# A change to a kernel

A Trainium2 kernel in Tile. Each change is traced through the code before it is run; then its result is given, and at the end why.

## The inputs

From the reference program:

~~~python
D_MODEL = 1024
BATCH = 1
SEQ = 1024
DEPTH = 2
HEAD_DIM = 64
POOL_WIDTH = D_MODEL // 4
POOL_WINDOWS = (2, 4, 8, 16)
N_POOL_GROUPS = len(POOL_WINDOWS)
POOL_GC = POOL_WIDTH // N_POOL_GROUPS
ATTN_WIDTH = D_MODEL - POOL_WIDTH
N_ATTN_HEADS = ATTN_WIDTH // HEAD_DIM
DIL_PATTERNS = ((128, 1), (512, 4), (2048, 16))
HEADS_PER_PATTERN = N_ATTN_HEADS // len(DIL_PATTERNS)
ROT_DIM = HEAD_DIM // 4
ROPE_THETA = 500000.0
BLK = 128
D_FF = 4 * D_MODEL
PLE_DIM = 256
EPS = 1e-6
kernel_name = "hybrid_pool_dilated_attn_block"
_drawn_inputs = setup_inputs
def setup_inputs(seed: int = 0) -> dict:
    key = jax.random.key(seed)
    ks = jax.random.split(key, 16)
    f32 = jnp.float32
    n_in = POOL_WIDTH + 3 * ATTN_WIDTH
    return {
        "x": jax.random.normal(ks[0], (BATCH, SEQ, D_MODEL), f32),
        "p": jax.random.normal(ks[1], (DEPTH, BATCH, SEQ, PLE_DIM), f32),
        "positions": jnp.broadcast_to(jnp.arange(SEQ, dtype=jnp.int32), (BATCH, SEQ)),
        "norm1": 1.0 + 0.02 * jax.random.normal(ks[2], (DEPTH, D_MODEL), f32),
        "w_in": jax.random.normal(ks[3], (DEPTH, D_MODEL, n_in), f32) * D_MODEL ** -0.5,
        "pool_w": jax.random.normal(ks[4], (DEPTH, N_POOL_GROUPS, POOL_GC, POOL_GC), f32) * POOL_GC ** -0.5,
        "pool_scale": 1.0 + 0.02 * jax.random.normal(ks[5], (DEPTH, POOL_WIDTH), f32),
        "w_out": jax.random.normal(ks[6], (DEPTH, POOL_WIDTH + ATTN_WIDTH, D_MODEL), f32) * (POOL_WIDTH + ATTN_WIDTH) ** -0.5,
        "norm2": 1.0 + 0.02 * jax.random.normal(ks[7], (DEPTH, D_MODEL), f32),
        "w_up": jax.random.normal(ks[8], (DEPTH, D_MODEL, D_FF), f32) * D_MODEL ** -0.5,
        "w_down": jax.random.normal(ks[9], (DEPTH, D_FF, D_MODEL), f32) * D_FF ** -0.5,
        "norm3": 1.0 + 0.02 * jax.random.normal(ks[10], (DEPTH, D_MODEL), f32),
        "w_gate": jax.random.normal(ks[11], (DEPTH, D_MODEL, D_MODEL), f32) * D_MODEL ** -0.5,
        "w_ple": jax.random.normal(ks[12], (DEPTH, PLE_DIM, D_MODEL), f32) * PLE_DIM ** -0.5,
        "final_norm": 1.0 + 0.02 * jax.random.normal(ks[13], (D_MODEL,), f32),
    }
def setup_inputs(seed=0):
    import zlib
    import numpy as np
    out = dict(_drawn_inputs(seed))
    spreads = {}
    factors = {'norm1': 5.388,
     'pool_scale': 5.692,
     'norm3': 200.0,
     'final_norm': 20.915,
     'norm2': 8.0,
     'p': 4.846,
     'w_gate': 6.936,
     'w_ple': 4.843}
    for name, (base, spread) in spreads.items():
        noise = np.random.default_rng([zlib.crc32(name.encode()), seed]).standard_normal(out[name].shape)
        drawn = base * np.exp(spread * noise) if base else spread * noise
        out[name] = __import__('jax').numpy.asarray(drawn.astype(out[name].dtype))
    for name, factor in factors.items():
        out[name] = (out[name] * factor).astype(out[name].dtype)
    return out
~~~

## The kernel

This version passes the check below. Parts that the changes do not touch are left out, as marked.

~~~python
import heapq
import math
import numpy as np
import concourse.bass as bass
import concourse.tile as tile
from concourse import mybir
F32 = mybir.dt.float32
F32R = mybir.dt.float32r
I32 = mybir.dt.int32
AF = mybir.ActivationFunctionType
OP = mybir.AluOpType
S = 1024
D = 1024
NK = D // 128
DEPTH = 2
# ... lines 16 to 21 left out
C_ID = 0
C_MASK = (128, 384, 640)
C_INVF, C_SGN, C_ROT, C_NROT, C_INVW, C_CNT = 768, 769, 770, 771, 772, 774
C_ALL = 774 + 32
G_N1, G_N2, G_N3, G_FIN, G_PS, G_ALL = 0, 16, 32, 48, 56, 60
# ... lines 27 to 52 left out
class Clock:
    def __init__(self):
        self.now = 0.0
        self.heap = []
        self.n = 0
        self.waiting = set()
    def at(self, delay, fn):
        self.n += 1
        heapq.heappush(self.heap, (self.now + delay, self.n, fn))
    def tick(self, ns):
# ... lines 63 to 74 stand in the diff
    def until(self, done):
        while not done():
            heapq.heappop(self.heap)[2]()
def body(nc, tc, pools, A, out):
    sb, small, ps, dr = pools
    ck = Clock()
    def blk(name, dt=F32, shape=(128, 1024)):
        return sb.tile(list(shape), dt, name=name, tag="b")
    def bank(name, tag, shape=(128, 512)):
        return ps.tile(list(shape), F32, name=name, tag=tag)
    def f(t):
        return t.bitcast(F32)
    def hs(hf):
        return slice(hf * 512, hf * 512 + 512)
    cst = small.tile([128, C_ALL], F32, name="cst", bufs=1)
    ident = cst[:, C_ID:C_ID + 128]
    xt = [blk(f"x{t}") for t in range(8)]
    xr = A["x"].rearrange("b (j r) d -> r (b j) d", r=8)
    nc.sync.dma_start(out=cst[:, :128], in_=A["consts"][:, :128])
    for t in range(4):
        nc.sync.dma_start(out=xt[t], in_=xr[t])
    pos_i = small.tile([1, S], I32, name="pos_i", bufs=1)
    nc.scalar.dma_start(out=pos_i, in_=A["positions"])
    nc.scalar.dma_start(out=cst[:, C_INVF:], in_=A["consts"][:, C_INVF:])
    grow = small.tile([G_ALL, 128], F32, name="grow", bufs=1)
    for nm, off, n in (("norm1", G_N1, 16), ("norm2", G_N2, 16), ("norm3", G_N3, 16),
                       ("pool_scale", G_PS, 4)):
        nc.scalar.dma_start(out=grow[off:off + n], in_=A[nm].rearrange("l (k p) -> (l k) p", p=128))
    nc.scalar.dma_start(out=grow[G_FIN:G_FIN + 8],
                        in_=A["final_norm"].rearrange("(k p) -> k p", p=128))
# ... lines 105 to 111 stand in the diff
                i = self.loaded
                self.raw[i] = []
                for src, k0, nk, c0, ncol, gain in self.groups[i]:
                    t = blk(f"{self.name}r{i}", F32, (128, nk, ncol))
                    nc.sync.dma_start(out=t, in_=src[k0 * 128:(k0 + nk) * 128, c0:c0 + ncol]
# ... lines 117 to 139 stand in the diff
            self.begun = i + 1
# ... lines 141 to 162 stand in the diff
        wi, wo, wu, wd, wg = (A[n][L] for n in ("w_in", "w_out", "w_up", "w_down", "w_gate"))
        g1 = G_N1 + 8 * L
# ... lines 165 to 186 left out
    WP = Weights(pgroups, "wp")
# ... lines 188 to 193 left out
    gt = small.tile([128, G_ALL], F32, name="gt", bufs=1)
# ... lines 195 to 198 left out
    def cc(c):
        return cst[:, c:c + 1]
    def rotary():
        row = small.tile([1, 128], F32, name="row", bufs=1)
        nc.vector.memset(row, 1.0)
        posf = small.tile([1, S], F32, name="posf", bufs=1)
        nc.vector.tensor_copy(posf.rearrange("p (r j) -> p r j", r=8),
                              pos_i.rearrange("p (j r) -> p r j", r=8))
        ang = blk("ang")
        for hf in range(2):
            p = bank("posb", "s")
            nc.tensor.matmul(p, row, posf[:, hs(hf)], start=True, stop=True)
            nc.vector.tensor_scalar(ang[:, hs(hf)], p, cc(C_INVF), None, op0=OP.mult)
# ... lines 212 to 224 left out
        nc.scalar.activation(sn, ang, AF.Sin, scale=cc(C_SGN))
# ... lines 226 to 232 left out
    class Norm:
# ... lines 234 to 239 left out
        def add(self, src, hf):
            if self.sq is None:
                self.sq = blk(f"sq_{self.name}")
            if self.first[hf]:
                self.first[hf] = False
                nc.scalar.activation(self.sq[:, hs(hf)], src, AF.Square)
# ... lines 246 to 251 stand in the diff
            if p is None:
                p = bank(f"ss_{self.name}", "o")
# ... lines 254 to 265 stand in the diff
            nc.vector.tensor_scalar(q, q, -0.5, 1.5, op0=OP.mult, op1=OP.add)
            nc.vector.tensor_tensor(r, r, q, op=OP.mult)
            self.rt = r
        def bcast(self):
            self.bc = blk(f"rs_{self.name}")
            for hf in range(2):
                p = bank(f"rb_{self.name}{hf}", "e")
                for i in range(4):
# ... lines 274 to 279 stand in the diff
            for fn in self.pend:
                fn()
            self.pend = []
        def later(self, fn):
            if self.ready:
                fn()
            else:
                self.pend.append(fn)
# ... lines 288 to 309 stand in the diff
        return blk(name + "H", F32R), blk(name + "L", F32R)
    def products(p, w, rhs, cols, first=True, last=True):
        n = len(w)
        for i in range(n):
            (wh, wl), (h, l) = w[i], rhs[i]
            ck.need((id(h), cols.start // 512))
            nc.tensor.matmul(p, wh, h[:, cols], start=first and i == 0, stop=False)
            nc.tensor.matmul(p, wh, l[:, cols], start=False, stop=False)
            nc.tensor.matmul(p, wl, h[:, cols], start=False, stop=last and i == n - 1)
            ck.tick(650.0)
    def wk(w, ks, c0=0):
        h, l = w[0]
        return [(h[:, k, c0:c0 + 128], l[:, k, c0:c0 + 128]) for k in ks]
    norm = Norm("a0")
    hT = [pair(f"h0_{m}") for m in range(8)]
    rot = rotary()
    next(rot)
    ssq = small.tile([128, 8], F32, name="ssq", bufs=1)
    def x_sq(t):
        j = blk("xsq")
        nc.scalar.activation(j, xt[t], AF.Square, accum_out=ssq[:, t:t + 1])
    def x_turn(hf, m, tag):
        p = bank(f"xp{hf}{m}", tag)
# ... lines 333 to 347 stand in the diff
    ck.at(9500.0, lambda: tabs.extend(next(rot)))
    ck.at(9000.0, lambda: nc.scalar.dma_start(out=cst[:, 128:C_INVF], in_=A["consts"][:, 128:C_INVF]))
    def layer(L, hT, norm, tabs):
        last = L == DEPTH - 1
        st_d = dr.tile([2, S, 8], F32, name=f"st_d{L}")
        ml = [small.tile([128, 8, 8], F32, name=f"ml{g}_{L}", tag=f"ml{g}", bufs=1)
              for g in range(3)]
        mlp = [small.tile([128, 8, 8], F32, name=f"mlp{g}_{L}", tag=f"mlp{g}", bufs=1)
# ... lines 356 to 366 left out
        def scaled_tables():
            c, s = blk(f"c{L}"), blk(f"s{L}")
            nc.vector.tensor_tensor(c, tabs[0], norm.bc, op=OP.mult)
# ... lines 370 to 378 stand in the diff
            if g == 1:
                return t.rearrange("p (l b s a) -> p s l b a", l=4, b=2, s=2)[:, hf]
            return t[:, hs(hf)]
        def from_half(a, g):
            if g == 0:
                return a.rearrange("p (r n a) -> p r n a", r=4, n=8)
            if g == 1:
                return a.rearrange("p (l b a) -> p l b a", l=4, b=2)
            return a
        def rot_evac(p, dst, g, hf):
            t = blk("rot")
            a, b = t[:, :512], t[:, 512:]
# ... lines 391 to 400 stand in the diff
                norm.room()
                p = bank(f"in{L}", "mm")
                products(p, wk(w, range(8)), hT, hs(hf))
# ... lines 404 to 410 stand in the diff
                    for m in range(2):
                        if len(ws) <= m:
                            ws.append(W.next())
                        norm.room()
# ... lines 415 to 421 left out
        oT = {}
        vdone = set()
        def vok(g, n, p):
            return ((2, n) if g == 2 else (g, p, n // 4)) in vdone
        def in_v(g):
            vs = []
            for m in range(2):
                vt = blk(f"vt{g}{m}_{L}")
                v = blk(f"v{g}{m}_{L}", F32, (128, 8, 128))
                def evac(p, hf, vt=vt):
                    nc.vector.tensor_tensor(to_group(vt, g, hf), from_half(p, g),
                                            from_half(norm.bc[:, hs(hf)], g), op=OP.mult)
                in_tile(evac)
                vs.append(v)
                def turn(b, vt=vt, v=v, m=m):
                    p = bank(f"vp{g}_{L}", "e", (128, 4, 128))
# ... lines 438 to 554 stand in the diff
            r = slice(rows, 128)
            if d < 8:
                eng.tensor_tensor(dst[r, d * 128:], src[r, d * 128:], src[r, :1024 - d * 128], op=OP.add)
            w = dst[r, :d * 128].rearrange("p (r j) -> p r j", r=d)
# ... lines 559 to 562 left out
        sums = {}
# ... lines 564 to 576 left out
        def mix_out(m):
            u = us[m]
            y = blk(f"py{m}")
            for i in range(2):
                r = slice(64 * i, 64 * i + 64)
                s = sums[m][i]
                nc.vector.scalar_tensor_tensor(y[r], s[r], cst[r, C_INVW + m:C_INVW + m + 1], u[r],
                                               op0=OP.mult, op1=OP.subtract)
                def head(t):
                    return t[r].rearrange("p (r j) -> p r j", r=8)[:, :, 0:2]
                ct = cst[r, C_CNT + 16 * m:C_CNT + 16 * m + 16].rearrange("p (r j) -> p r j", r=8)
# ... lines 588 to 610 stand in the diff
            nc.vector.tensor_tensor(mx, mlp[0][:, :, 0:4], mlp[1][:, :, 0:4], op=OP.max)
# ... lines 612 to 618 stand in the diff
            nc.vector.tensor_tensor(dn, dn, lf[:, 2], op=OP.add)
# ... lines 620 to 644 stand in the diff
            for kk in range(8):
                h, l = hT[kk]
                wh, wl = (x[:, kk % 4] for x in w[kk // 4])
                nc.tensor.matmul(p, h[:, tc_], wh, start=kk == 0, stop=False)
                nc.tensor.matmul(p, l[:, tc_], wh, start=False, stop=False)
                nc.tensor.matmul(p, h[:, tc_], wl, start=False, stop=kk == 7)
# ... lines 651 to 699 stand in the diff
            ys = []
            for m in range(8):
                w = W.next()
                y = pair(f"y{m}")
                ys.append(y)
                for hf in range(2):
                    norm2.room()
                    p = bank(f"up{L}", "mm")
                    products(p, wk(w, range(8)), hg, hs(hf))
                    def evac(p=p, hf=hf, y=y):
# ... lines 710 to 718 stand in the diff
                pT = ple_in(L)
            for m in range(8):
                w = W.next()
                if c == 3:
                    hg3.append(pair(f"g3_{m}_{L}"))
                for hf in range(2):
                    p = bank(f"dn{L}", "mm")
                    products(p, wk(w, range(8)), ys, hs(hf))
                    a = acc[m][:, hs(hf)]
                    nc.vector.tensor_tensor(a, a, p, op=OP.add)
# ... lines 729 to 761 stand in the diff
            for m in range(8):
                w = W.next()
# ... lines 764 to 773 left out
        nxt = Norm("fin")
        orow = out.rearrange("b (j r) d -> r (b j) d", r=8)
        def finish_tile(t, i):
            ot = blk("ot")
            for m in range(8):
                ck.need((id(acc[m]), t // 4))
            for q in range(2):
                p = bank("fp", "e")
# ... lines 782 to 787 stand in the diff
                    nc.scalar.activation(ot[:, hs(q)], p, AF.Copy, scale=nxt.rt[:, i:i + 1])
            nc.sync.dma_start(out=orow[t], in_=ot)
        for hf in range(2):
            for m in range(8):
                w = W.next()
                if m % 4 == 0:
                    wp = WP.next(prefetch=False)
                    if hf * 8 + m < 12:
                        WP.load_to(WP.i + 1)
                if m % 4 == 3:
# ... lines 798 to 810 stand in the diff
        src = A["p"][L].rearrange("b (j r) d -> (b j) r d", r=8)
        for a in range(2):
            nc.sync.dma_start(out=pr[a], in_=src[:, 4 * a:4 * a + 4])
        pT = [pair(f"p{m}_{L}") for m in range(2)]
        def turn():
            for hf in range(2):
                for m in range(2):
                    p = bank("pp", "e")
# ... lines 819 to 826 stand in the diff
    for L in range(DEPTH):
        hT, norm = layer(L, hT, norm, tabs if L == 0 else None)
        tabs = None
_INS = ["x", "p", "positions", "norm1", "w_in", "pool_w", "pool_scale", "w_out", "norm2", "w_up",
        "w_down", "norm3", "w_gate", "w_ple", "final_norm"]
NB = 47
def kernel(**inputs):
    import concourse.bacc as bacc
    from concourse.bass_utils import run_bass_kernel_spmd
    nc = bacc.Bacc("TRN2", target_bir_lowering=False, num_devices=1)
# ... lines 837 to 846 left out
    with tile.TileContext(nc) as tc:
        with tc.tile_pool(name="sb", bufs=NB) as sb, tc.tile_pool(name="small", bufs=6) as small, \
                tc.tile_pool(name="dr", bufs=1, space=bass.MemoryType.DRAM) as dr, \
                tc.tile_pool(name="ps", bufs=2, space=bass.MemoryType.PSUM) as ps, \
                tc.manual_schedule():
            class PS:
                def tile(self, shape, dt, name, tag):
                    return ps.tile(shape, dt, name=name, tag=tag, bufs={"mm": 3, "s": 2, "e": 2, "o": 1}[tag])
# ... lines 855 to 857 left out
~~~

## The check

Each version is built for the chip and then run in the instruction-level simulator with its race detector on. The run must end, and the outputs must be finite and agree with the reference within bounds. A version can fail by a data race, a semaphore race, a deadlock, NaN or inf, wrong values, a read of memory that it has not written, or a refusal by the build. The simulator fills memory that was never written with NaN and refuses most reads of bytes that still belong to an earlier tile. Tile gives a tile its slot at its first write; tiles of one tag take their slots in the order in which the code first writes them, while other ready work may be reordered; a deadlock over slots is found when the kernel is built.

## Change 1, to the kernel above

~~~diff
--- before.py
+++ after.py
@@ -63,12 +63,19 @@
         self.now += ns
         while self.heap and self.heap[0][0] <= self.now:
             heapq.heappop(self.heap)[2]()
-    def hold(self, delay, key, fn):
-        self.waiting.add(key)
-        def run():
-            fn()
-            self.waiting.discard(key)
-        self.at(delay, run)
+    def go(self, gen, key=None, delay=0.0):
+        if key is not None:
+            self.waiting.add(key)
+        def step():
+            d = next(gen, None)
+            if d is not None:
+                self.at(d, step)
+            elif key is not None:
+                self.waiting.discard(key)
+        if delay:
+            self.at(delay, step)
+        else:
+            step()
     def need(self, key):
         while key in self.waiting:
             heapq.heappop(self.heap)[2]()
@@ -105,7 +112,7 @@
     class Weights:
         def __init__(self, groups, name):
             self.groups, self.name = groups, name
-            self.raw, self.hl, self.todo = {}, {}, {}
+            self.raw, self.hl = {}, {}
             self.loaded = self.begun = self.i = 0
         def load_to(self, n):
             while self.loaded < min(n, len(self.groups)):
@@ -117,23 +124,27 @@
                                       .rearrange("(k p) c -> p k c", p=128))
                     self.raw[i].append(t)
                 self.loaded += 1
-        def ops(self, i):
+        def ops(self, i, gap):
             for j, (src, k0, nk, c0, ncol, gain) in enumerate(self.groups[i]):
                 raw = self.raw[i][j]
                 h, l = self.hl[i][j]
                 if gain is None:
                     nc.scalar.activation(h, raw, AF.Copy)
-                    yield
+                    yield 1300.0
                     nc.vector.tensor_tensor(l, raw, f(h), op=OP.subtract)
-                    yield
+                    yield gap
                     continue
+                def low(k):
+                    nc.vector.scalar_tensor_tensor(l[:, k], raw[:, k], gs[k], f(h[:, k]),
+                                                   op0=OP.mult, op1=OP.subtract)
+                gs = [gt[:, gain + k0 + k:gain + k0 + k + 1] for k in range(nk)]
                 for k in range(nk):
-                    g = gt[:, gain + k0 + k:gain + k0 + k + 1]
-                    nc.scalar.activation(h[:, k], raw[:, k], AF.Copy, scale=g)
-                    nc.vector.scalar_tensor_tensor(l[:, k], raw[:, k], g, f(h[:, k]),
-                                                   op0=OP.mult, op1=OP.subtract)
-                    yield
-        def begin(self, i, gap=900.0):
+                    nc.scalar.activation(h[:, k], raw[:, k], AF.Copy, scale=gs[k])
+                    if k:
+                        low(k - 1)
+                    yield gap
+                low(nk - 1)
+        def begin(self, i, gap=900.0, delay=0.0):
             if i >= len(self.groups) or i < self.begun:
                 return
             self.load_to(i + 1)
@@ -141,22 +152,17 @@
             self.hl[i] = [(blk(f"{self.name}h{i}", F32R, (128, nk, ncol)),
                            blk(f"{self.name}l{i}", F32R, (128, nk, ncol)))
                           for _, _, nk, _, ncol, _ in self.groups[i]]
-            it = self.todo[i] = self.ops(i)
-            def step():
-                if next(it, it) is not it:
-                    ck.at(gap, step)
-            step()
+            ck.go(self.ops(i, gap), (self.name, i), delay)
         def next(self, prefetch=True):
             i = self.i
             self.i += 1
             self.begin(i)
-            for _ in self.todo.pop(i):
-                pass
+            ck.need((self.name, i))
             self.raw.pop(i, None)
             self.hl.pop(i - 1, None)
             if prefetch:
                 self.load_to(i + 3)
-                self.begin(i + 1)
+                self.begin(i + 1, delay=600.0)
             return self.hl[i]
     groups, pgroups = [], []
     for L in range(DEPTH):
@@ -246,6 +252,7 @@
                 return
             t = blk(f"sqt_{self.name}")
             nc.scalar.activation(t[:, :512], src, AF.Square)
+            yield 700.0
             nc.gpsimd.tensor_tensor(self.sq[:, hs(hf)], self.sq[:, hs(hf)], t[:, :512], op=OP.add)
         def compact(self, ts, p=None):
             n = len(ts)
@@ -254,12 +261,16 @@
                 for i, t in enumerate(ts):
                     nc.tensor.matmul(p[:, i:i + 1], self.sq[:, t * 128:t * 128 + 128], one,
                                      start=True, stop=True)
+                ck.now += 100.0 * n
+                yield 500.0
             v = small.tile([128, 8], F32, name=f"v_{self.name}", tag="nv", bufs=2)[:, :n]
             s = small.tile([128, 8], F32, name=f"s_{self.name}", tag="ns", bufs=2)[:, :n]
             r = small.tile([128, 8], F32, name=f"r_{self.name}", tag="nr", bufs=2)[:, :n]
             q = small.tile([128, 8], F32, name=f"q_{self.name}", tag="nq", bufs=2)[:, :n]
             nc.vector.tensor_scalar(v, p[:, :n], 1.0 / D, EPS, op0=OP.mult, op1=OP.add)
+            yield 300.0
             nc.scalar.activation(s, v, AF.Sqrt)
+            yield 1700.0
             nc.vector.reciprocal(r, s)
             nc.vector.tensor_tensor(q, r, r, op=OP.mult)
             nc.vector.tensor_tensor(q, q, v, op=OP.mult)
@@ -274,6 +285,8 @@
                     t = 4 * hf + i
                     nc.tensor.transpose(p[:, i * 128:i * 128 + 128],
                                         self.rt[:, t:t + 1].to_broadcast([128, 128]), ident)
+                ck.now += 430.0
+                yield 500.0
                 nc.scalar.activation(self.bc[:, hs(hf)], p, AF.Copy)
         def done(self):
             self.ready = True
@@ -288,22 +301,27 @@
         def room(self):
             if len(self.pend) >= 3:
                 ck.until(lambda: self.ready)
-        def start(self, d1, d2, after=None, sums=None):
-            ck.at(d1, lambda: self.compact(range(8), sums))
-            def fin():
-                self.bcast()
+        def start(self, delay, after=None, sums=None):
+            def chain():
+                yield from self.compact(range(8), sums)
+                yield 900.0
+                yield from self.bcast()
+                yield 700.0
                 if after:
                     after()
+                    yield 2500.0
                 self.done()
-            ck.at(d1 + d2, fin)
+            ck.go(chain(), delay=delay)
     def split(dst, src, hf, gain=None):
         h, l = dst
         s = hs(hf)
         if gain is None:
             nc.scalar.activation(h[:, s], src, AF.Copy)
+            yield 700.0
             nc.vector.tensor_tensor(l[:, s], src, f(h[:, s]), op=OP.subtract)
         else:
             nc.scalar.activation(h[:, s], src, AF.Copy, scale=gain)
+            yield 700.0
             nc.vector.scalar_tensor_tensor(l[:, s], src, gain, f(h[:, s]),
                                            op0=OP.mult, op1=OP.subtract)
     def pair(name):
@@ -333,15 +351,18 @@
         for i in range(4):
             nc.tensor.transpose(p[:, i * 128:i * 128 + 128],
                                 xt[4 * hf + i][:, m * 128:m * 128 + 128], ident)
-        split(hT[m], p, hf)
+        ck.now += 430.0
+        yield 500.0
+        yield from split(hT[m], p, hf)
     for t in range(4):
         x_sq(t)
     for m in range(8):
-        x_turn(0, m, ("mm", "s", "e")[m % 3])
+        for _ in x_turn(0, m, ("mm", "s", "e")[m % 3]):
+            pass
         if m == 3:
             W.begin(0, 300.0)
     for m in range(8):
-        ck.hold(800.0 + 900.0 * m, (id(hT[m][0]), 1), lambda m=m: x_turn(1, m, ("s", "e")[m % 2]))
+        ck.go(x_turn(1, m, ("s", "e")[m % 2]), (id(hT[m][0]), 1), 800.0 + 900.0 * m)
     for t in range(4, 8):
         ck.at(2000.0 + 1800.0 * (t - 4), lambda t=t: x_sq(t))
     tabs = []
@@ -370,9 +391,9 @@
             nc.vector.tensor_tensor(s, tabs[1], norm.bc, op=OP.mult)
             tb["c"], tb["s"] = c, s
         if L == 0:
-            norm.start(11000.0, 1500.0, scaled_tables, ssq)
+            norm.start(11000.0, scaled_tables, ssq)
         else:
-            norm.start(6500.0, 3500.0, scaled_tables)
+            norm.start(6000.0, scaled_tables)
         def to_group(t, g, hf):
             if g == 0:
                 return t.rearrange("p (n r a) -> p r n a", n=8, r=8)[:, 4 * hf:4 * hf + 4]
@@ -391,10 +412,10 @@
             nc.vector.stream_shuffle(a, p, SWAP)
             nc.vector.tensor_tensor(b, p, tb["c"][:, hs(hf)], op=OP.mult)
             nc.gpsimd.tensor_tensor(a, a, tb["s"][:, hs(hf)], op=OP.mult)
-            def add():
-                nc.vector.tensor_tensor(to_group(dst, g, hf), from_half(a, g), from_half(b, g),
-                                        op=OP.add)
-            ck.hold(2200.0, (id(dst), hf), add)
+            yield 2600.0
+            nc.vector.tensor_tensor(to_group(dst, g, hf), from_half(a, g), from_half(b, g), op=OP.add)
+        def go_rot(p, dst, g, hf):
+            ck.go(rot_evac(p, dst, g, hf), (id(dst), hf))
         def in_tile(evac):
             w = W.next()
             for hf in range(2):
@@ -404,7 +425,7 @@
                 norm.later(lambda p=p, hf=hf: evac(p, hf))
         def in_qk(name, g):
             ts = [blk(f"{name}{m}_{L}") for m in range(2)]
-            evs = [lambda p, hf, t=t: rot_evac(p, t, g, hf) for t in ts]
+            evs = [lambda p, hf, t=t: go_rot(p, t, g, hf) for t in ts]
             if L == 0 and name == "q0":
                 ws = [W.next()]
                 for hf in range(2):
@@ -438,117 +459,112 @@
                     for i in range(4):
                         n = 4 * b + i
                         nc.tensor.transpose(p[:, i], vt[:, n * 128:n * 128 + 128], ident)
+                    ck.now += 430.0
+                    yield 500.0
                     nc.scalar.activation(v[:, 4 * b:4 * b + 4], p, AF.Copy)
                     vdone.add((g, m, b))
-                ck.at(2500.0, lambda turn=turn: turn(0))
-                ck.at(3500.0, lambda turn=turn: turn(1))
+                ck.go(turn(0), delay=2000.0)
+                ck.go(turn(1), delay=3000.0)
             return vs
-        def unit(g, n, p, q, k, vget, o):
-            u = {}
+        stats = [0, 0, 0]
+        left = [8, 8, 8]
+        def stats_out(g, n):
+            if g == 2:
+                return
+            if g == 0:
+                dst = st_d[0].rearrange("(r n a) e -> n r a e", r=8, n=8)[n]
+            else:
+                dst = st_d[1].rearrange("(s x a) e -> x s a e", s=2, x=8)[n]
+            nc.gpsimd.dma_start(out=dst, in_=ml[g][:, n])
+            if n == 7:
+                nc.gpsimd.dma_start(out=mlp[g], in_=st_d[g].rearrange("(t c) e -> c t e", c=128))
+        def unit(g, n, ps_, q, k, vget, o, lag):
             two = (n > 0) if g == 0 else (n % 2 == 1) if g == 1 else False
             nb = 2 if two else 1
+            np_ = len(ps_)
             K = 128 * nb
-            mk = cst[:, C_MASK[g]:C_MASK[g] + 256] if g < 2 else cst[:, C_MASK[2]:C_MASK[2] + 128]
-            mk = mk[:, -K:] if g < 2 and nb == 2 else (mk[:, 128:256] if g < 2 else mk)
-            def a():
+            if g == 2:
+                mk = cst[:, C_MASK[2]:C_MASK[2] + 128]
+            else:
+                mk = cst[:, C_MASK[g] + 256 - K:C_MASK[g] + 256]
+            heads = [(i, hh, 2 * p + hh) for i, p in enumerate(ps_) for hh in range(2)]
+            for p in ps_:
                 for t in (q[p], k[p]):
                     for hf in range(2):
                         ck.need((id(t), hf))
-                sp = [bank(f"s{g}", "s", (128, 256)) for _ in range(2)]
-                k0 = (n - nb + 1) * 128
-                for hh in range(2):
-                    r = slice(64 * hh, 64 * hh + 64)
-                    nc.tensor.matmul(sp[hh][:, :K], q[p][r, n * 128:n * 128 + 128],
-                                     k[p][r, k0:k0 + K], start=True, stop=True)
-                sm = blk(f"sm{g}", F32, (128, 2, 256))
-                u["sm"] = sm
-                for hh in range(2):
-                    h = 2 * p + hh
-                    nc.vector.tensor_tensor_reduce(sm[:, hh, :K], sp[hh][:, :K], mk, 1.0, -3.0e38,
-                                                   OP.add, OP.max, ml[g][:, n, h:h + 1])
-                nm = small.tile([128, 2], F32, name="nm", tag="nm", bufs=6)
-                nc.vector.tensor_scalar(nm, ml[g][:, n, 2 * p:2 * p + 2], -0.125, None, op0=OP.mult)
-                for hh in range(2):
-                    h = 2 * p + hh
-                    nc.scalar.activation(sm[:, hh, :K], sm[:, hh, :K], AF.Exp, bias=nm[:, hh:hh + 1],
-                                         scale=0.125, accum_out=ml[g][:, n, 4 + h:5 + h])
-                ck.now += 218.0 * nb
-                stats[g] += 1
-                if g < 2 and p == 1:
-                    if g == 0:
-                        dst = st_d[0].rearrange("(r n a) e -> n r a e", r=8, n=8)[n]
-                    else:
-                        dst = st_d[1].rearrange("(s x a) e -> x s a e", s=2, x=8)[n]
-                    nc.gpsimd.dma_start(out=dst, in_=ml[g][:, n])
-                    if n == 7:
-                        nc.gpsimd.dma_start(out=mlp[g], in_=st_d[g].rearrange("(t c) e -> c t e", c=128))
-            def b():
-                ep = bank(f"e{g}", "e", (128, 4, 128))
-                for hh in range(2):
-                    for kb in range(nb):
-                        nc.tensor.transpose(ep[:, hh * nb + kb],
-                                            u["sm"][:, hh, kb * 128:kb * 128 + 128], ident)
-                if g == 2:
-                    if n % 4 == 0:
-                        ets[p] = blk("et2", F32, (128, 8, 128))
-                    et = ets[p][:, 2 * (n % 4):2 * (n % 4) + 2]
-                else:
-                    et = blk(f"et{g}", F32, (128, 4, 128))
-                u["et"] = et
-                if (2 * n + p) % 2:
-                    nc.vector.tensor_copy(et[:, :2 * nb], ep[:, :2 * nb])
-                else:
-                    nc.scalar.activation(et[:, :2 * nb], ep[:, :2 * nb], AF.Copy)
-                ck.now += 107.0 * 2 * nb
-            def c():
-                if not vok(g, n, p):
-                    ck.at(1000.0, c)
-                    return
-                op = bank(f"o{g}", "o", (128, 128))
-                for hh in range(2):
-                    for kb in range(nb):
-                        nc.tensor.matmul(op[64 * hh:64 * hh + 64], vget(n - nb + 1 + kb, 2 * p + hh),
-                                         u["et"][:, hh * nb + kb], start=kb == 0, stop=kb == nb - 1)
+            sp = [bank(f"s{g}", "s", (128, np_, K)) for _ in range(2)]
+            k0 = (n - nb + 1) * 128
+            for i, hh, h in heads:
+                r = slice(64 * hh, 64 * hh + 64)
+                p = ps_[i]
+                nc.tensor.matmul(sp[hh][:, i], q[p][r, n * 128:n * 128 + 128],
+                                 k[p][r, k0:k0 + K], start=True, stop=True)
+            ck.now += 218.0 * nb * np_
+            yield 350.0
+            sm = blk(f"sm{g}", F32, (128, np_, 2, K))
+            for i, hh, h in heads:
+                nc.vector.tensor_tensor_reduce(sm[:, i, hh], sp[hh][:, i], mk, 1.0, -3.0e38,
+                                               OP.add, OP.max, ml[g][:, n, h:h + 1])
+            nm = small.tile([128, 2 * np_], F32, name="nm", tag="nm", bufs=6)
+            h0 = 2 * ps_[0]
+            nc.vector.tensor_scalar(nm, ml[g][:, n, h0:h0 + 2 * np_], -0.125, None, op0=OP.mult)
+            yield 500.0 + 300.0 * nb * np_
+            for j, (i, hh, h) in enumerate(heads):
+                nc.scalar.activation(sm[:, i, hh], sm[:, i, hh], AF.Exp, bias=nm[:, j:j + 1],
+                                     scale=0.125, accum_out=ml[g][:, n, 4 + h:5 + h])
+            stats[g] += np_
+            yield 900.0 * np_ + 300.0
+            if ps_[-1] == 1:
+                stats_out(g, n)
+            ep = bank(f"e{g}", "e", (128, np_, 2, nb, 128))
+            for i, hh, h in heads:
+                for kb in range(nb):
+                    nc.tensor.transpose(ep[:, i, hh, kb], sm[:, i, hh, kb * 128:kb * 128 + 128], ident)
+            ck.now += 107.0 * 2 * nb * np_
+            yield 300.0
+            et = blk(f"et{g}", F32, (128, np_, 2, nb, 128))
+            if (n + ps_[0]) % 2:
+                nc.vector.tensor_copy(et, ep)
+            else:
+                nc.scalar.activation(et, ep, AF.Copy)
+            yield 900.0 + lag
+            while not all(vok(g, n, p) for p in ps_):
+                yield 500.0
+            op = bank(f"o{g}", "o", (128, np_, 128))
+            for i, hh, h in heads:
+                for kb in range(nb):
+                    nc.tensor.matmul(op[64 * hh:64 * hh + 64, i], vget(n - nb + 1 + kb, h),
+                                     et[:, i, hh, kb], start=kb == 0, stop=kb == nb - 1)
+            ck.now += 107.0 * 2 * nb * np_
+            yield 300.0
+            for i, p in enumerate(ps_):
                 if g == 0:
                     nc.scalar.activation(o[p].rearrange("p (r n a) -> p n r a", r=8, n=8)[:, n],
-                                         op.rearrange("p (r a) -> p r a", r=8), AF.Copy)
+                                         op[:, i].rearrange("p (r a) -> p r a", r=8), AF.Copy)
                 elif g == 1:
                     nc.scalar.activation(o[p].rearrange("p (s x a) -> p x s a", s=2, x=8)[:, n],
-                                         op.rearrange("p (s a) -> p s a", s=2), AF.Copy)
+                                         op[:, i].rearrange("p (s a) -> p s a", s=2), AF.Copy)
                 else:
-                    nc.scalar.activation(o[p][:, n * 128:n * 128 + 128], op, AF.Copy)
-                ck.now += 218.0 * nb
-                left[g] -= 1
-            return a, b, c
-        left = [16, 16, 16]
-        stats = [0, 0, 0]
-        ets = {}
-        c2 = {}
-        def attend(g, q, k, vget, base, gap, d1, d2):
+                    nc.scalar.activation(o[p][:, n * 128:n * 128 + 128], op[:, i], AF.Copy)
+        def attend(g, q, k, vget, base, gap, lag=0.0):
             o = [blk(f"o{g}{p}_{L}") for p in range(2)]
             oT[g] = o
             i = 0
             for n in range(8):
-                for p in range(2):
-                    a, b, c = unit(g, n, p, q, k, vget, o)
-                    ck.at(base + gap * i, a)
-                    ck.at(base + gap * i + d1, b)
-                    if g < 2:
-                        ck.at(base + gap * i + d1 + d2, c)
-                    else:
-                        c2[n, p] = c
+                for ps_ in (((0, 1),) if g == 2 else ((0,), (1,))):
+                    ck.go(unit(g, n, ps_, q, k, vget, o, lag), ("o", g, n, ps_[-1]), base + gap * i)
                     i += 1
         for g in range(2):
             q = in_qk(f"q{g}", g)
             k = in_qk(f"k{g}", g)
             v = in_v(g)
             attend(g, q, k, lambda n, h, v=v: v[h // 2][:, n, 64 * (h % 2):64 * (h % 2) + 64],
-                   5000.0, 3400.0, 5000.0, 3000.0)
+                   5000.0, 3400.0)
         q = in_qk("q2", 2)
         k = in_qk("k2", 2)
         v2 = [blk(f"v2{a}_{L}", F32, (128, 4, 256)) for a in range(2)]
         attend(2, q, k, lambda n, h: v2[n // 4][:, n % 4, 64 * h:64 * h + 64],
-               3000.0, 1350.0, 4000.0, 0.0)
+               3500.0, 2500.0)
         us = [blk(f"u{m}_{L}") for m in range(2)]
         cat = {}
         def shift(eng, dst, src, d, rows):
@@ -588,23 +604,33 @@
                 t = small.tile([128, 8, 2], F32, name="pt", tag="pt", bufs=2)
                 nc.vector.tensor_tensor(t[r], head(s), ct, op=OP.mult)
                 nc.vector.tensor_tensor(head(y), t[r], head(u), op=OP.subtract)
-            cat[m] = pair(f"cat{m}_{L}")
+                yield 1600.0
+            c = G_PS + 2 * L + m
             for hf in range(2):
                 p = bank(f"pm{m}", "e")
                 nc.tensor.matmul(p, pw[:, m], y[:, hs(hf)], start=True, stop=True)
-                c = G_PS + 2 * L + m
-                split(cat[m], p, hf, gt[:, c:c + 1])
-            ck.now += 1716.0
+                ck.now += 858.0
+                yield 400.0
+                yield from split(cat[m], p, hf, gt[:, c:c + 1])
         for m in range(2):
             def u_evac(p, hf, m=m):
                 nc.vector.tensor_tensor(us[m][:, hs(hf)], p, norm.bc[:, hs(hf)], op=OP.mult)
             in_tile(u_evac)
             mix_sums(m)
-        ck.at(4000.0, lambda: mix_out(0))
-        ck.at(15000.0, lambda: mix_out(1))
+            cat[m] = pair(f"cat{m}_{L}")
+            for hf in range(2):
+                ck.waiting.add((id(cat[m][0]), hf))
+        def mixed(m):
+            yield from mix_out(m)
+            for hf in range(2):
+                ck.waiting.discard((id(cat[m][0]), hf))
+        ck.go(mixed(0), delay=3000.0)
+        ck.go(mixed(1), delay=13000.0)
         jd = small.tile([128, 3, 8, 4], F32, name="jd", tag="jd", bufs=1)
         def joint():
-            ck.until(lambda: stats == [16, 16, 16])
+            while stats != [16, 16, 16]:
+                yield 500.0
+            yield 1500.0
             mx = small.tile([128, 8, 4], F32, name="jm", tag="jm", bufs=1)
             lf = small.tile([128, 3, 8, 4], F32, name="jl", tag="jl", bufs=1)
             dn = small.tile([128, 8, 4], F32, name="jn", tag="jn", bufs=1)
@@ -612,7 +638,9 @@
             nc.vector.tensor_tensor(mx, mx, mlp[2][:, :, 0:4], op=OP.max)
             for g in range(3):
                 nc.vector.tensor_tensor(jd[:, g], mlp[g][:, :, 0:4], mx, op=OP.subtract)
+            yield 900.0
             nc.scalar.activation(jd, jd, AF.Exp, scale=0.125)
+            yield 400.0
             for g in range(3):
                 nc.vector.tensor_tensor(lf[:, g], mlp[g][:, :, 4:8], jd[:, g], op=OP.mult)
             nc.vector.tensor_tensor(dn, lf[:, 0], lf[:, 1], op=OP.add)
@@ -620,25 +648,35 @@
             nc.vector.reciprocal(dn, dn)
             for g in range(3):
                 nc.vector.tensor_tensor(jd[:, g], jd[:, g], dn, op=OP.mult)
-        def weigh(g, p):
+        def weigh(g, p, hf):
+            ck.need("joint")
             i = 2 * g + p
-            cat[2 + i] = pair(f"cat{2 + i}_{L}")
-            we = blk("we", F32, (128, 8, 128))
+            if g == 2:
+                for n in range(4 * hf, 4 * hf + 4):
+                    ck.need(("o", 2, n, 1))
+            we = blk("we", F32, (128, 8, 128))[:, :4]
             nc.scalar.activation(we.rearrange("p t (h d) -> p t h d", h=2),
-                                 jd[:, g, :, 2 * p:2 * p + 2][:, :, :, None]
-                                 .to_broadcast([128, 8, 2, 64]), AF.Copy)
-            for hf in range(2):
-                pp = bank(f"wb{L}", "s")
-                for j in range(4):
-                    nc.tensor.transpose(pp[:, j * 128:j * 128 + 128], we[:, 4 * hf + j], ident)
-                o = oT[g][p][:, hs(hf)]
-                nc.vector.tensor_tensor(o, o, pp, op=OP.mult)
-                split(cat[2 + i], o, hf)
-            ck.now += 8 * 107.0
+                                 jd[:, g, 4 * hf:4 * hf + 4, 2 * p:2 * p + 2][:, :, :, None]
+                                 .to_broadcast([128, 4, 2, 64]), AF.Copy)
+            yield 1000.0
+            pp = bank(f"wb{L}", "s")
+            for j in range(4):
+                nc.tensor.transpose(pp[:, j * 128:j * 128 + 128], we[:, j], ident)
+            ck.now += 428.0
+            yield 300.0
+            o = oT[g][p][:, hs(hf)]
+            nc.vector.tensor_tensor(o, o, pp, op=OP.mult)
+            yield 800.0
+            yield from split(cat[2 + i], o, hf)
         w = W.next()
-        ck.hold(2000.0, "joint", joint)
-        for i in range(4):
-            ck.hold(5000.0 + 3600.0 * i, ("cat", 2 + i), lambda i=i: weigh(i // 2, i % 2))
+        ck.go(joint(), "joint", 500.0)
+        n = 0
+        for hf in range(2):
+            for i in range(4):
+                if hf == 0:
+                    cat[2 + i] = pair(f"cat{2 + i}_{L}")
+                ck.go(weigh(i // 2, i % 2, hf), (id(cat[2 + i][0]), hf), 5500.0 + 1800.0 * n)
+                n += 1
         for t in range(8):
             p = bank(f"v2p{L}", "mm", (128, 256))
             tc_ = slice(t * 128, t * 128 + 128)
@@ -651,49 +689,37 @@
                 if kk < 7:
                     ck.tick(330.0)
             nc.scalar.activation(v2[t // 4][:, t % 4], p, AF.Copy, scale=norm.rt[:, t:t + 1])
-            vdone.add((2, t))
+            ck.at(600.0, lambda t=t: vdone.add((2, t)))
             ck.tick(330.0)
-            for pp_ in range(2):
-                ck.at(900.0 + 300.0 * pp_, c2[t, pp_])
-        ck.until(lambda: 0 in cat and 1 in cat)
-        for i in range(4):
-            ck.need(("cat", 2 + i))
+            if t in (4, 7):
+                for i in (4, 5):
+                    if t == 4:
+                        cat[2 + i] = pair(f"cat{2 + i}_{L}")
+                    hf = t // 7
+                    ck.go(weigh(2, i % 2, hf), (id(cat[2 + i][0]), hf), 2500.0 + 900.0 * (i - 4))
         acc, hg = [], []
         norm2 = Norm(f"b{L}")
         def out_evac(p, m, hf):
             h, l = hT[m]
             a = acc[m][:, hs(hf)]
             nc.vector.tensor_tensor(a, p, f(h[:, hs(hf)]), op=OP.add)
+            yield 200.0
             nc.gpsimd.tensor_tensor(a, a, f(l[:, hs(hf)]), op=OP.add)
-            def rest():
-                c = G_N2 + 8 * L + m
-                split(hg[m], a, hf, gt[:, c:c + 1])
-                norm2.add(a, hf)
-            ck.hold(2600.0, (id(hg[m][0]), hf), rest)
+            yield 1700.0
+            c = G_N2 + 8 * L + m
+            yield from split(hg[m], a, hf, gt[:, c:c + 1])
+            yield from norm2.add(a, hf)
+        catl = [cat[i] for i in range(8)]
         for m in range(8):
             w = W.next()
             acc.append(blk(f"acc{m}_{L}"))
             hg.append(pair(f"g2_{m}_{L}"))
-            if m == 0:
-                ps_ = [bank(f"po{L}", "mm") for _ in range(2)]
-                for hf in range(2):
-                    products(ps_[hf], wk(w, range(6)), [cat[i] for i in range(6)], hs(hf), last=False)
-                ck.until(lambda: left == [0, 0, 0])
-                weigh(2, 0)
-                weigh(2, 1)
-                for hf in range(2):
-                    products(ps_[hf], wk(w, range(6, 8)), [cat[i] for i in range(6, 8)], hs(hf),
-                             first=False)
-                    out_evac(ps_[hf], m, hf)
-                catl = [cat[i] for i in range(8)]
-                cat.clear()
-                continue
             for hf in range(2):
                 p = bank(f"po{L}", "mm")
                 products(p, wk(w, range(8)), catl, hs(hf))
-                out_evac(p, m, hf)
+                ck.go(out_evac(p, m, hf), (id(hg[m][0]), hf))
         catl = None
-        norm2.start(6500.0, 3500.0)
+        norm2.start(6000.0)
         norm3 = None
         hg3 = []
         for c in range(4):
@@ -710,9 +736,11 @@
                         r = blk("relu")[:, :512]
                         nc.vector.scalar_tensor_tensor(r, p, 0.0, norm2.bc[:, hs(hf)],
                                                        op0=OP.max, op1=OP.mult)
+                        yield 800.0
                         nc.scalar.activation(r, r, AF.Square)
-                        split(y, r, hf)
-                    norm2.later(evac)
+                        yield from split(y, r, hf)
+                    ck.waiting.add((id(y[0]), hf))
+                    norm2.later(lambda e=evac, y=y, hf=hf: ck.go(e(), (id(y[0]), hf)))
             if c == 3:
                 hg = None
                 norm3 = Norm(f"c{L}")
@@ -729,33 +757,37 @@
                     if c == 3:
                         def rest(a=a, m=m, hf=hf):
                             cg = G_N3 + 8 * L + m
-                            split(hg3[m], a, hf, gt[:, cg:cg + 1])
-                            norm3.add(a, hf)
-                        ck.hold(800.0, (id(hg3[m][0]), hf), rest)
+                            yield from split(hg3[m], a, hf, gt[:, cg:cg + 1])
+                            yield from norm3.add(a, hf)
+                        ck.go(rest(), (id(hg3[m][0]), hf), 800.0)
         ys = None
-        norm3.start(6500.0, 3500.0)
+        norm3.start(6000.0)
         def gate_half(w, wp, m, hf, dst, nrm):
             norm3.room()
             p = bank(f"gt{L}", "mm")
             products(p, wk(w, range(8)), hg3, hs(hf))
             def evac():
+                ck.need("ple")
                 pq = bank(f"pl{L}", "s")
                 products(pq, wk(wp, range(2), (m % 4) * 128), pT, hs(hf))
                 t = blk("sig")[:, :512]
                 a = acc[m][:, hs(hf)]
                 nc.vector.tensor_tensor(t, p, norm3.bc[:, hs(hf)], op=OP.mult)
+                yield 800.0
                 nc.scalar.activation(t, t, AF.Sigmoid)
-                def rest():
-                    nc.vector.tensor_tensor(t, t, pq, op=OP.mult)
-                    nc.vector.tensor_tensor(a, a, t, op=OP.add)
-                    if dst is not None:
-                        split(dst, a, hf)
-                    nrm.add(a, hf)
-                    if dst is None:
-                        c = G_FIN + m
-                        nc.scalar.activation(a, a, AF.Copy, scale=gt[:, c:c + 1])
-                ck.hold(1500.0, (id(dst[0]) if dst else id(acc[m]), hf), rest)
-            norm3.later(evac)
+                yield 800.0
+                nc.vector.tensor_tensor(t, t, pq, op=OP.mult)
+                nc.vector.tensor_tensor(a, a, t, op=OP.add)
+                yield 1400.0
+                if dst is not None:
+                    yield from split(dst, a, hf)
+                yield from nrm.add(a, hf)
+                if dst is None:
+                    c = G_FIN + m
+                    nc.scalar.activation(a, a, AF.Copy, scale=gt[:, c:c + 1])
+            key = (id(dst[0]) if dst else id(acc[m]), hf)
+            ck.waiting.add(key)
+            norm3.later(lambda: ck.go(evac(), key))
         if not last:
             nxt = Norm(f"a{L + 1}")
             hn = []
@@ -782,6 +814,8 @@
                 for mm in range(4):
                     nc.tensor.transpose(p[:, mm * 128:mm * 128 + 128],
                                         acc[4 * q + mm][:, t * 128:t * 128 + 128], ident)
+                ck.now += 430.0
+                yield 400.0
                 if q:
                     nc.vector.tensor_scalar(ot[:, hs(q)], p, nxt.rt[:, i:i + 1], None, op0=OP.mult)
                 else:
@@ -798,13 +832,15 @@
                     WP.begin(WP.i)
                 gate_half(w, wp, m, hf, None, nxt)
             if hf == 0:
-                ck.at(6000.0, lambda: nxt.compact(range(4)))
+                ck.go(nxt.compact(range(4)), delay=8000.0)
                 for i in range(4):
-                    ck.at(11000.0 + 3000.0 * i, lambda i=i: finish_tile(i, i))
+                    ck.go(finish_tile(i, i), delay=13000.0 + 3000.0 * i)
         ck.until(lambda: not ck.heap)
-        nxt.compact(range(4, 8))
+        ck.go(nxt.compact(range(4, 8)))
+        ck.until(lambda: not ck.heap)
         for i in range(4):
-            finish_tile(4 + i, i)
+            for _ in finish_tile(4 + i, i):
+                pass
         return None, None
     def ple_in(L):
         pr = [blk(f"pr{a}", F32, (128, 4, 256)) for a in range(2)]
@@ -819,8 +855,10 @@
                     for i in range(4):
                         nc.tensor.transpose(p[:, i * 128:i * 128 + 128],
                                             pr[hf][:, i, m * 128:m * 128 + 128], ident)
-                    split(pT[m], p, hf)
-        ck.at(20000.0, turn)
+                    ck.now += 430.0
+                    yield 400.0
+                    yield from split(pT[m], p, hf)
+        ck.go(turn(), "ple", 20000.0)
         WP.load_to(WP.i + 1)
         ck.at(60000.0, lambda: WP.begin(WP.i))
         return pT
~~~

### Trace

1. The hunks in order.
- Clock: `hold` becomes `go`, which steps a generator. Each yielded delay re-enters the heap at `self.now + d`, and the key leaves `waiting` at the end.
- Weights: `ops` yields delays, `low(k)` trails by one, `begin` gains a delay, and `next` waits on `(self.name, i)`. Tag "b".
- Norm: `add` yields 700 before its gpsimd add; `compact` and `bcast` yield; `start` becomes one chain with one delay.
- `split` yields 700 between h and l; `x_turn` becomes a generator.
- `layer`: `norm.start(11000.0, ...)` for L=0, `norm.start(6000.0, ...)` for L=1.
- `rot_evac` and `turn` become generators; `unit` merges a, b and c. Group 2 takes both pairs at once: banks "s" (128,2,128), "e" (128,2,2,1,128), "o" (128,2,128).
- `mix_out`, `joint` and `weigh` become generators, `weigh` per half; the v2 loop launches group 2's `weigh`.
- `out_evac`, up `evac`, down `rest`, gate `evac`, `finish_tile` and the `turn` in `ple_in` become generators with new delays.

2. Clock. `tick` does `self.now += ns`, then pops entries due at or before `now`. A step that runs late schedules its successor from the late `now`, so a chain rounds up to the next tick at every yield, while a fixed delay rounds once. `need` and `until` pop the minimum without moving `now`, which keeps due order only among the entries already on the heap. Can a generator be re-entered? Its own step is off the heap while it runs, so a nested `need` cannot pop it.

3. Weights. For nk=8, `low(k-1)` runs one step after the activation that wrote `h[:, k-1]`, and `low(7)` ends it. `ck.need((self.name, i))` stands before `self.raw.pop(i, None)`, so every h and l write is issued before a reader. Closed by that line.

4. Banks. Group 2: `sp` is 2*128*4 = 1024 bytes, `ep` 512*4 = 2048, `op` 256*4 = 1024. Each fits a 2 KiB bank. Groups 0 and 1 with nb=2: `sp` 1024 bytes, `ep` 2048. In `op`, pairs i=0 and i=1 share partitions but use columns 0-127 and 128-255. Could a start in one column range spoil the other's partial sum? For group 2 nb=1, so each output is one matmul with start and stop and nothing accumulates across it. The Trainium skill's PSUM page says that `first_mm` clears bits and not data, so finished columns survive. For groups 0 and 1 np_=1, and the two heads write partitions 0-63 and 64-127, which are different quadrants.

5. Masks. For g<2, `C_MASK[g] + 256 - K` gives the last K columns, as before. `sm` is (128,np_,2,K), all of which the reductions write. `heads` for (0,1) lists h = 0,1,2,3, matching `nm` columns j from `h0 = 0`. `stats` still reaches 16: 8 units of 2, or 16 of 1. `left` becomes unused.

6. Slots of tag "b" in the v2 loop. Group 2 now holds up to eight `et` tiles instead of four. A rough count there: hT 16, weights about 7, o 6, et 4 to 5, v2 1 to 2, cat up to 10, pool tiles about 4. That is near or above 47. Does it close a cycle? Waiting `et` tiles are released by PV matmuls whose outputs go to "o" banks and then to `o` tiles, which take their slots at the copies of unit n=0, and `v2[0]` or `v2[1]` is already written or next in line. Ready PE work can therefore free slots without a new "b" tile, once `o` is first written. The exact total cannot be formed, since pool lines are left out; this remains a risk, not a finding.

7. `weigh`. At t=4 `hf = 4 // 7 = 0`; at t=7 `hf = 1`. `ck.need("joint")` orders `jd`, and `ck.need(("o", 2, n, 1))` orders group 2's `o`. Groups 0 and 1 have no such wait, but their units started at most 5000+3400*15 after their `attend`, with a whole group's q, k and u projections behind them. Keys on `cat` match those `products` waits for.

8. Readers of `sq`. `compact` has no `need` on the adds; only its delay places it after the last `norm.add`. Each `norm.start` therefore needs testing with 650 ns ticks.
- norm2: last `out_evac` at T. 200 runs at 650; +1700 = 2350 runs at 2600; +700 = 3300 runs at 3900; +700 = 4600 runs at 5200. `compact` is due at 6000. Safe.
- norm3: 800 runs at 1300; 2000 at 2600; 3300 at 3900. Safe against 6000.
- final, hf=0: gate `evac` has yields 800, 800, 1400, 700; with rounding the last runs at 5850. `compact` is due at 8000. Safe.

9. Next norm of layer 0, which layer 1 starts with `norm.start(6000.0, scaled_tables)`. Take m=7, hf=1 of the gate. `go(evac(), key)` runs the `pq` products, then yields 800 at time T. Layer 1 follows with `compact` due at T+6000. Ticks come from the first q tile's `products`, 650 each:
- 800: runs at 1300, the sigmoid.
- 2100: runs at 2600, the multiply and the add into `a`.
- 4000: runs at 4550, h of `split`.
- 5250: runs at 5850, l of `split`, then `add`'s Square into `t`.
- 6550: runs in the same tick as `compact`, right after its `ck.now += 100.0 * n`: `nc.gpsimd.tensor_tensor(self.sq[...], ...)`.
`compact` is due at 6000 and runs at 6500, before the add due at 6550. Even without rounding the chain needs 4400; the rounding makes its last step due only at 6550.

10. Does something force the chain earlier? `products` waits on `(id(h), cols.start // 512)`. The key of the last half is `(id(hn[7]), 1)`, which the hf=1 pass asks for only at its i=7, near 5200+4550 = 9750. The hf=0 pass asks for `(id(hn[7]), 0)` near 4550; that chain began about 6500 earlier and has ended by about 650. `W.next()` for q0: its eight 900 ns steps, each rounded to 1300, end about 11050 after the preceding `W.next()`, while one m takes 2*(5200+1300) = 13000, so nothing is popped. Lines 764-773 and part of the q/k path are left out; the printed lines give no drain there. Before the change the add came from one `hold(1500.0, ...)`, well ahead of 6500.

11. Consequence. The matmuls of `compact` read all of `sq`, columns 512-1023 included, before the m=7 term is issued. Tile orders the later gpsimd write after that read, so no race and no unwritten bytes arise; `sq` holds a finite sum of seven of eight blocks. For half the tokens `rt` is about sqrt(8/7), or 7 %, too large. It scales q, k, v (through `norm.bc` and `norm.rt`) and the pool inputs in layer 1, and the logits of those tokens by up to 14 %. norm1 is scaled by 5.388 and pool_scale by 5.692, so the shift should be visible in the output.

12. Remaining places. `finish_tile` reads `nxt.rt` at 13830 or later; the `compact` started at 8000 ends by about 13500, so it is set. The last `compact` runs through `until`. `ck.need("ple")` guards `pT`.

13. Ranking. The early `compact` of layer 1's first norm follows from the printed delays and is deterministic; it gives finite wrong values. The slot pressure of step 6 is only possible, and would surface at build as a deadlock. The forecast is wrong values, with some doubt over the left-out lines and the bound's width.

Verdict before the run: it gives wrong values (chance of passing: 21 in 100).

### Result

The version deadlocked.

~~~text
DeadlockException: Deadlock detected!
Tile wl36_4387 (needed by I-4401, InstTensorTensor from kernel.py::134) is waiting for a slot of tag 'b' of pool 'sb' (bufs=47); all of that tag's slots are held by acc0_0_3206, acc1_0_3299, acc2_0_3370, acc3_0_3443, acc4_0_3516, acc5_0_3589, acc6_0_3662, acc7_0_3735, g2_0_0H_3207, g2_0_0L_3208, g2_1_0H_3300, g2_1_0L_3301, g2_2_0H_3371, g2_2_0L_3372, g2_3_0H_3444, g2_3_0L_3445, g2_4_0H_3517, g2_4_0L_3518, g2_5_0H_3590, g2_5_0L_3591, g2_6_0H_3663, g2_6_0L_3664, g2_7_0H_3736, g2_7_0L_3737, relu_4382, rs_b0_3898, wh35_4318, wh36_4386, wl35_4319, wr36_4316, wr37_4384, y0H_3808, y0L_3809, y1H_3892, [cut]
If the tiles on a line above must be live at the same time, raise bufs= for their tag or give some of them another tag.
  line 885, in kernel: with tile.TileContext(nc) as tc:
~~~

## Trying a fix

The printed holders include `acc` 8, `g2` 16, `relu_4382`, `rs_b0`, `wh35`, `wl35`, `wh36`, `wr36` and `wr37`, 31 in all. The cut list likely ends with all sixteen `y` tiles: 47. At T the last up half writes `relu`. `begin(i + 1, delay=600.0)` runs `wh36` at 650 and `wl36`, due 1950, at 1950. The change's yields in `evac` and `split` leave the last `y` subtraction due 2000, run at 2600. It alone frees `relu`, but stands behind `wl36` on VectorE, and the down matmuls that free `wh35` need that `y`. The repair must finish every `y` before the down loop takes weight slots; 47 then suffice. Step 9 names the same slip, a fixed delay overtaking a lengthened chain: `compact` at 6500, the add due 6550. Its delay is mended too.

~~~diff
--- before.py
+++ after.py
@@ -394,5 +394,5 @@
             norm.start(11000.0, scaled_tables, ssq)
         else:
-            norm.start(6000.0, scaled_tables)
+            norm.start(8000.0, scaled_tables)
         def to_group(t, g, hf):
             if g == 0:
@@ -746,4 +746,7 @@
                 norm3 = Norm(f"c{L}")
                 pT = ple_in(L)
+            for y in ys:
+                for hf in range(2):
+                    ck.need((id(y[0]), hf))
             for m in range(8):
                 w = W.next()
~~~

The waits issue the last subtraction before `wr37`, `wh36` and `wl36`, so `relu` no longer depends on a later slot. Counting 25 for `acc`, `g2` and `rs_b0`, 16 for `y` and six weight tiles gives 47, with none spare. At 8000, layer 1's `compact` follows the add at 7150. The gate phase and the fourth down pass are also nearly full and rest partly on left-out lines, so another slot deadlock is the main risk; passing is somewhat likelier than not. Chance of passing: 64 in 100.

The patched version passed the check.

The run bears out that the order of issue was the fault; the patched version was not run on a chip. The patch puts the rest of the last relu chain ahead of the conversion of `wh36` and `wl36` in each queue; work on different engines may still overlap. "The repair must finish every `y`" is too strong: one more slot, if SBUF has room for it, would also break this cycle, though that was not run. The 8000 hunk, resting partly on left-out lines 764-773, is unproven; `compact` still lacks a `need` on its adds.

## Why change 1 failed

The message gives the first half of the rule: a tile whose first write finds every slot of its tag held waits. The code gives the second: the cycle closes when every holder's release depends on that write, through queue order or through data. Here the last read of `relu` is queued behind the write of `wl36` on VectorE, and the other releases wait on one of the two. Before the change `evac` issued everything at once, so `relu` was read out ahead of the weight subtract and its slot was free again.

On a chip. The build stops while the instructions are being ordered, so no program exists and nothing reaches a chip.

The trace in hindsight. Step 6 stopped short. It counted tag "b" only in the v2 loop, called the total impossible to form, and rested on "Ready PE work can therefore free slots". No step counted the up/down phase, whose main tiles are printed: `acc`, `hg`, `ys`, `norm2.bc`, two weight pairs, two raw tiles from `self.load_to(i + 3)`, and `relu`. Step 3 checked `ops` only for write before read and never asked where the new `yield 1300.0` puts its subtract against the new `yield 800.0` and `yield 700.0` of `evac`. Steps 8 and 9 had the method, both chains run over 650 ns ticks, but used it only for `sq`.

Step 13 ranked slot pressure as "only possible" below an early `compact`, which it called deterministic. No run shows the wrong values of step 11: the build stopped first, and the patched version raises that delay. Step 10 rested on no drain being printed, with lines 764-773 left out.

To carry over. When synchronous evacuations become delayed steps, count the live tiles of the fullest phase against `bufs`. Where the count goes above `bufs`, check that some holder can be released without the write that needs the new slot, following both queue order and waits between engines. A write issued ahead of one such read is harmless if another slot can still come free.
